# A change to a kernel

A Trainium2 kernel in Tile. Each change is traced through the code before it is run; then its result is given, and at the end why.

## The inputs

From the reference program:

~~~python
D_MODEL = 1024
BATCH = 1
SEQ = 256
DEPTH = 2
CHUNK = 128
EPS = 1e-6
A_GROUPS = 4
A_GROUP_DIM = 128
A_WIDTH = A_GROUPS * A_GROUP_DIM
B_HEADS = 4
B_KEY_DIM = 64
B_VAL_DIM = 128
B_QK_WIDTH = B_HEADS * B_KEY_DIM
B_V_WIDTH = B_HEADS * B_VAL_DIM
B_GATE_RANK = 16
B_GATE_NORMALIZER = 16.0
EVEN_SPLITS = (A_WIDTH, A_WIDTH, B_QK_WIDTH, B_QK_WIDTH, B_GATE_RANK, B_V_WIDTH, B_V_WIDTH)
EVEN_IN = sum(EVEN_SPLITS)
EVEN_MIX_WIDTH = A_WIDTH + B_V_WIDTH
C_HEADS = 16
C_HEAD_DIM = 64
C_WIDTH = C_HEADS * C_HEAD_DIM
ODD_SPLITS = (C_WIDTH, C_WIDTH, C_WIDTH, C_WIDTH, C_HEADS)
ODD_IN = sum(ODD_SPLITS)
D_FF_DENSE = 2816
N_EXPERTS = 8
TOP_K = 2
D_FF_EXPERT = 3584
N_EVEN = (DEPTH + 1) // 2
N_ODD = DEPTH // 2
kernel_name = "hybrid_gmlp_gla_fox_moe_trunk"
_drawn_inputs = setup_inputs
def setup_inputs(seed: int = 0) -> dict:
    key = jax.random.key(seed)
    ks = iter(jax.random.split(key, 32))
    f32 = jnp.float32
    def nrm(shape, scale):
        return jax.random.normal(next(ks), shape, f32) * scale
    def gain(shape):
        return 1.0 + 0.05 * jax.random.normal(next(ks), shape, f32)
    d = D_MODEL
    return {
        "x": jax.random.normal(next(ks), (BATCH, SEQ, d), f32),
        "even_norm_mix": gain((N_EVEN, d)),
        "even_w_in": nrm((N_EVEN, d, EVEN_IN), d ** -0.5),
        "even_gate_up": nrm((N_EVEN, B_GATE_RANK, B_QK_WIDTH), B_GATE_RANK ** -0.5),
        "even_gate_bias": nrm((N_EVEN, B_QK_WIDTH), 0.1),
        "even_w_s": nrm((N_EVEN, A_GROUPS, CHUNK, CHUNK), CHUNK ** -0.5),
        "even_b_s": 1.0 + 0.1 * jax.random.normal(next(ks), (N_EVEN, A_GROUPS, CHUNK), f32),
        "even_ln_g": gain((N_EVEN, A_WIDTH)),
        "even_ln_b": nrm((N_EVEN, A_WIDTH), 0.02),
        "even_head_g": gain((N_EVEN, B_HEADS, B_VAL_DIM)),
        "even_w_o": nrm((N_EVEN, EVEN_MIX_WIDTH, d), EVEN_MIX_WIDTH ** -0.5),
        "even_norm_ffn": gain((N_EVEN, d)),
        "even_ffn_w1": nrm((N_EVEN, d, D_FF_DENSE), d ** -0.5),
        "even_ffn_w3": nrm((N_EVEN, d, D_FF_DENSE), d ** -0.5),
        "even_ffn_w2": nrm((N_EVEN, D_FF_DENSE, d), D_FF_DENSE ** -0.5),
        "odd_norm_mix": gain((N_ODD, d)),
        "odd_w_in": nrm((N_ODD, d, ODD_IN), d ** -0.5),
        "odd_forget_bias": 2.0 + 0.5 * jax.random.normal(next(ks), (N_ODD, C_HEADS), f32),
        "odd_q_g": gain((N_ODD, C_HEAD_DIM)),
        "odd_k_g": gain((N_ODD, C_HEAD_DIM)),
        "odd_w_o": nrm((N_ODD, C_WIDTH, d), C_WIDTH ** -0.5),
        "odd_norm_ffn": gain((N_ODD, d)),
        "odd_router": nrm((N_ODD, d, N_EXPERTS), d ** -0.5),
        "odd_exp_w1": nrm((N_ODD, N_EXPERTS, d, D_FF_EXPERT), d ** -0.5),
        "odd_exp_w3": nrm((N_ODD, N_EXPERTS, d, D_FF_EXPERT), d ** -0.5),
        "odd_exp_w2": nrm((N_ODD, N_EXPERTS, D_FF_EXPERT, d), D_FF_EXPERT ** -0.5),
        "final_norm": gain((d,)),
    }
def setup_inputs(seed=0):
    import zlib
    import numpy as np
    out = dict(_drawn_inputs(seed))
    spreads = {}
    factors = {'even_ln_b': 3.491, 'odd_q_g': 4.599, 'odd_k_g': 4.676}
    for name, (base, spread) in spreads.items():
        noise = np.random.default_rng([zlib.crc32(name.encode()), seed]).standard_normal(out[name].shape)
        drawn = base * np.exp(spread * noise) if base else spread * noise
        out[name] = __import__('jax').numpy.asarray(drawn.astype(out[name].dtype))
    for name, factor in factors.items():
        out[name] = (out[name] * factor).astype(out[name].dtype)
    return out
~~~

## The kernel

This version passes the check below. Parts that the changes do not touch are left out, as marked.

~~~python
import numpy as np
from contextlib import ExitStack
import concourse.bass as bass
import concourse.tile as tile
from concourse import mybir
from concourse.bass import ds
F32 = mybir.dt.float32
F32R = mybir.dt.float32r
BF16 = mybir.dt.bfloat16
U32 = mybir.dt.uint32
I32 = mybir.dt.int32
AF = mybir.ActivationFunctionType
OP = mybir.AluOpType
AX = mybir.AxisListType
# ... lines 15 to 20 stand in the diff
def shape_constants():
    c = np.zeros((128, C_N), np.float32)
    v = np.zeros((128, E_N), np.float32)
# ... lines 24 to 29 left out
    for i, m in enumerate(LEVELS):
# ... lines 31 to 34 left out
        tt = (r // m) * 2 * m + m + r % m
# ... lines 36 to 42 left out
def body(tc, A, out):
    nc = tc.nc
    V, S, T, G = nc.vector, nc.scalar, nc.tensor, nc.gpsimd
    ctx = ExitStack()
    with ctx:
        perm = ctx.enter_context(tc.tile_pool(name="perm", bufs=1))
        rawp = ctx.enter_context(tc.tile_pool(name="rawp", bufs=RAW_A))
        sp = ctx.enter_context(tc.tile_pool(name="sp", bufs=SPB))
        sm = ctx.enter_context(tc.tile_pool(name="sm", bufs=2))
        psum = ctx.enter_context(tc.tile_pool(name="psum", bufs=1, space=bass.MemoryType.PSUM))
        def P_mm():
            return psum.tile([128, 512], F32, name="mm", tag="mm", bufs=4)
        def P_tr():
            return psum.tile([128, 512], F32, name="tr", tag="tr", bufs=2)
        def P_y():
            return psum.tile([128, 512], F32, name="y", tag="y", bufs=2)
        big = ctx.enter_context(tc.tile_pool(name="big", bufs=1))
        x = perm.tile([128, 2, D], F32, name="x")
        xsrc = A["x"].rearrange("o (a p) d -> p (o a) d", p=128)
        ident = perm.tile([128, 128], F32, name="ident")
        G.memset(ident, 0.0)
        G.affine_select(ident, ident, pattern=[[-1, 128]], base=0, channel_multiplier=1,
# ... lines 65 to 75 left out
            return bass.AP(tensor=ap.tensor, offset=ap.offset, ap=[[0, 128], [1, n]])
        def gain(ap, eng=None):
            g = sm.tile([128, D], F32, name="gain", tag="gain", bufs=1)
# ... lines 79 to 84 stand in the diff
            r = raws[count[0] % len(raws)].tile([128, 2048], F32, name="raw", tag="raw")
            count[0] += 1
            return r[:, :k * n].rearrange("p (k n) -> p k n", k=k)
        def load(ap):
            k, n = ap.shape[1], ap.shape[2]
            step = min(k, 2048 // n)
            res = []
            for k0 in range(0, k, step):
                r = raw_tile(step, n)
# ... lines 94 to 99 stand in the diff
                k, n = r.shape[1], r.shape[2]
                step = min(k, 1024 // n)
                for k0 in range(0, k, step):
                    h = sp.tile([128, 1024], F32R, name="wh", tag="wh")
                    l = sp.tile([128, 1024], F32R, name="wl", tag="wl")
# ... lines 105 to 118 stand in the diff
            m = sm.tile([128, 16], F32, name="m", tag="ms")
            V.tensor_scalar(m[:, :n], ss, scale, EPS, op0=OP.mult, op1=OP.add)
            r = sm.tile([128, 16], F32, name="r", tag="rstd")
            G.tensor_tensor(r[:, :n], m[:, :n], nhalf[:, :n], op=OP.pow)
            return r
        def rstd_log(ss, n, scale):
            m = sm.tile([128, 16], F32, name="m", tag="ms")[:, :n]
            V.tensor_scalar(m, ss, scale, EPS, op0=OP.mult, op1=OP.add)
            r = sm.tile([128, 16], F32, name="r", tag="rstd")
# ... lines 128 to 130 left out
            t = sm.tile([128, 16], F32, name="t", tag="rt")[:, :n]
            V.tensor_mul(t, y, y)
            V.tensor_mul(t, t, m)
# ... lines 134 to 149 stand in the diff
                r = rstd_of(ss, 1, 1.0 / D)
            else:
                with tc.issue_after(after.ins):
                    r = rstd_of(ss, 1, 1.0 / D)
            for c in range(2):
                cs = slice(c * 512, (c + 1) * 512)
                yield c, h, V.scalar_tensor_tensor(h[:, cs], x[:, tt, cs], r[:, 0:1], g[:, cs],
                                                   op0=OP.mult, op1=OP.mult)
        def norm_T(g, keep=None):
            hh = perm.tile([128, 8, 256], F32R, name="hTh", tag="hTh")
            hl = perm.tile([128, 8, 256], F32R, name="hTl", tag="hTl")
            after = None
            for tt in range(2):
                ts = slice(tt * 128, (tt + 1) * 128)
                for half, h, after in rms(tt, g, after):
                    ins = to_T(h[:, half * 512:(half + 1) * 512], 4, hh[:, :, ts], hl[:, :, ts], half * 4)
                if keep is not None:
                    keep.append(h)
            if keep is not None:
                keep.append(ins)
            return hh, hl
        def tsl(a, k, tt):
            return (a[0][:, k, tt * 128:(tt + 1) * 128], a[1][:, k, tt * 128:(tt + 1) * 128])
# ... lines 173 to 176 left out
        def proj_g(aT, src, sink, n=512, tt_outer=False):
            w = split(load(src))
            K = len(w)
            ps = [P_mm(), P_mm()]
            if tt_outer:
# ... lines 182 to 194 stand in the diff
            for k in range(8):
                for j in range(nb):
                    wh, wl = (w[k][i][:, j * 128:(j + 1) * 128] for i in range(2))
                    o = ps[j][:, :256]
                    T.matmul(o, wh, aT[0][:, k], start=k == 0, stop=False)
                    T.matmul(o, wh, aT[1][:, k], start=False, stop=False)
                    T.matmul(o, wl, aT[0][:, k], start=False, stop=k == 7)
                    if k == 7:
                        sink(j, o)
                    if j % 2 == 1:
                        yield
        def drain(g):
            for _ in g:
                pass
        def weave(mains, side):
            wait = 0
            for m in mains:
                for _ in m:
                    while side is not None and wait <= 0:
                        wait = next(side, None)
                        if wait is None:
                            side = None
                    wait = (wait or 0) - 1
            if side is not None:
                drain(side)
        def proj(*a, **k):
            drain(proj_g(*a, **k))
        def proj_T(*a, **k):
            drain(proj_T_g(*a, **k))
# ... lines 224 to 237 left out
        def out_proj(mixT, src):
            for c in range(2):
                proj(mixT, wcols(src, c * 512, 512),
                     lambda tt, ps, c=c: add_x(tt, c * 512, 512, ps), tt_outer=True)
        last_silu = None
        def gated(ps1, ps3, n, pool=None):
            nonlocal last_silu
            s1 = (pool or sm).tile([128, 512], F32, name="s1", tag="s1", bufs=2)[:, :n]
            last_silu = S.activation(s1, ps1, AF.Silu)
            V.tensor_mul(s1, ps3, s1)
            return s1
        def dense_ffn(aT, fp):
            w1, w3, w2 = (A[f"even_ffn_w{i}"][0] for i in (1, 3, 2))
            F = w1.shape[1]
            fs = [(0, F % 512)] * (F % 512 > 0) + [(f0, 512) for f0 in range(F % 512, F, 512)]
            def turn(s1, n):
                res = []
                for tt in range(2):
                    fh = fp.tile([128, 4, 128], F32R, name="fh", tag="fh", bufs=2)
                    fl = fp.tile([128, 4, 128], F32R, name="fl", tag="fl", bufs=2)
                    to_T(s1[tt], n // 128, fh, fl, 0)
                    res.append((fh, fl))
                return res
            def down(f0, n, fT):
                w = split(load(w2[f0:f0 + n].rearrange("(k p) n -> p k n", p=128)))
                K = n // 128
# ... lines 264 to 272 stand in the diff
            for i, (f0, n) in enumerate(fs):
                p1, p3 = {}, {}
                g1 = proj_g(aT, wcols(w1, f0, n), p1.__setitem__, n, tt_outer=i == 0)
                for _ in range(9):
                    next(g1)
                if prev is not None:
                    fT = turn(prev[0], prev[2])
                drain(g1)
                if prev is not None:
                    down(prev[1], prev[2], fT)
                proj(aT, wcols(w3, f0, n), p3.__setitem__, n)
                prev = ([gated(p1[tt], p3[tt], n, fp) for tt in range(2)], f0, n)
            down(prev[1], prev[2], turn(prev[0], prev[2]))
        def even_mixer(mx):
# ... lines 287 to 290 left out
            rg = load(wcols(win, 1536, 128))
            rq = load(wcols(win, 1024, 512))
# ... lines 293 to 304 left out
            hT = norm_T(g)
# ... lines 306 to 333 left out
            drain(qk)
# ... lines 335 to 341 left out
            aT = mx.tile([128, 2, 2, 2, 128], F32, name="aT")
# ... lines 343 to 346 left out
            def linear_attention():
# ... lines 348 to 351 left out
                for b in range(2):
                    for c in range(2):
                        for p in range(2):
# ... lines 355 to 360 left out
                            pv = pd.rearrange("p (u t) -> p u t", u=4)
# ... lines 362 to 384 left out
                pt = P_tr()
# ... lines 386 to 390 left out
                for i, m in enumerate(LEVELS):
                    W = mx.tile([128, 2, 2, 128], F32, name="W", tag="W", bufs=2)
                    def lv(ap):
# ... lines 394 to 401 left out
                    for par in range(2):
                        sl = slice(par * 64, (par + 1) * 64)
                        pl = P_y()[:, 0:256]
# ... lines 405 to 500 left out
        def odd_mixer(mx, dram):
# ... lines 502 to 522 left out
                    def turn():
                        pt = P_tr()
                        for j in range(4):
                            T.transpose(pt[:, j * 128:(j + 1) * 128], n[:, j * 128:(j + 1) * 128], ident)
                        pv = pt.rearrange("p (j t) -> p j t", j=4)
                        dv = dst[:, c * 4:(c + 1) * 4, tt * 128:(tt + 1) * 128]
                        if scale is None:
                            S.activation(dv, pv, AF.Copy)
                        else:
                            V.tensor_scalar(dv, pv, scale, None, op0=OP.mult)
# ... lines 533 to 537 left out
            pt = P_tr()
# ... lines 539 to 570 left out
            rs = mx.tile([128, 2, 16], F32, name="rs")
            oall = mx.tile([128, 2, D], F32, name="oall")
            def scores(tt, hs):
                n = 128 * (tt + 1)
                nh = len(hs)
                ps = P_y()
# ... lines 577 to 593 left out
            def turn_p(lg):
                pt = P_tr()
# ... lines 596 to 637 left out
            def finish(tt):
                S.activation(og[:, tt], og[:, tt], AF.Sigmoid)
                for c in range(2):
                    o = og[:, tt, c * 512:(c + 1) * 512]
                    V.tensor_mul(o, oall[:, tt, c * 512:(c + 1) * 512], o)
                    to_T(o, 4, mh[:, :, tt * 128:(tt + 1) * 128], ml[:, :, tt * 128:(tt + 1) * 128], 4 * c)
            weave([proj_g(hT, wcols(win, 3072, 512), sink_og(0))], attention(0, 1, 8))
            last = proj_g(hT, wcols(win, 3584, 512), sink_og(1), tt_outer=True)
            def head():
                for _ in range(8):
                    next(last)
                    yield
            weave([head()], attention(1, 1, 8))
            weave([last], attention(1, 1, 12))
            mh = big.tile([128, 8, 256], F32R, name="fmh", tag="b0")
            ml = big.tile([128, 8, 256], F32R, name="fml", tag="b1")
# ... lines 654 to 656 left out
        def moe(mp):
            ew1, ew3, ew2 = (A[f"odd_exp_w{i}"][0] for i in (1, 3, 2))
            FC = ew1.shape[2] // 512
            def w_of(e, f):
                return (wcols(ew1[e], f * 512, 512), wcols(ew3[e], f * 512, 512),
                        ew2[e, f * 512:(f + 1) * 512].rearrange("(k p) n -> p k n", p=128))
            rw = mp.tile([128, 8, 16], F32R, name="rw")
            S.activation(rw[:, :, 0:8], rr, AF.Copy)
# ... lines 665 to 672 stand in the diff
            i8 = mp.tile([128, 2, 8], U32, name="i8")
            f8 = mp.tile([128, 2, 2], F32, name="f8")
            oh = mp.tile([128, 2, 8], F32, name="oh")
# ... lines 676 to 679 left out
            iota = cst[:, C_IOTA:C_IOTA + 128]
            first = w_of(0, 0)
            l1, l3 = load(first[0]), load(first[1])
            queue = {}
            def q(op, /, *a, **k):
                with ExitStack() as st:
                    for i in queue.values():
                        st.enter_context(tc.issue_after(i))
                    r = op(*a, **k)
                queue[r.ins.engine] = r.ins
# ... lines 690 to 696 stand in the diff
            w1 = []
# ... lines 698 to 704 stand in the diff
                q(V.tensor_scalar, rs[:, tt:tt + 1], rs[:, tt:tt + 1], 1.0 / D, EPS,
# ... lines 706 to 718 stand in the diff
            def lo_h(tt, c):
                ts = slice(tt * 128, (tt + 1) * 128)
# ... lines 721 to 731 stand in the diff
                q(S.activation, wh, l1[i // 2][:, (i % 2) * 2:(i % 2) * 2 + 2], AF.Copy)
                w1.extend((wh[:, j], wl[:, j]) for j in range(2))
            def lo_w(i):
                for j in range(2 * i, 2 * i + 2):
                    q(V.tensor_sub, w1[j][1], l1[i // 2][:, j % 4], w1[j][0].bitcast(F32))
            def route(tt, c):
                if c == 0:
                    pl[tt] = P_mm()[:, 0:16]
                for k in range(4 * c, 4 * c + 4):
                    a = tsl(hT, k, tt)
                    q(T.matmul, pl[tt], a[0], rw[:, k], start=k == 0, stop=False)
                    q(T.matmul, pl[tt], a[1], rw[:, k], start=False, stop=k == 7)
            def top(tt):
                q(V.tensor_reduce, lg[:, tt], pl[tt].rearrange("p (a e) -> p e a", a=2), axis=AX.X, op=OP.add)
                q(V.max, v8[:, tt], lg[:, tt])
                q(V.max_index, i8[:, tt], v8[:, tt], lg[:, tt])
                q(V.tensor_copy, f8[:, tt], i8[:, tt, 0:2])
                q(V.tensor_scalar, oh[:, tt], iota_e, f8[:, tt, 0:1], None, op0=OP.is_equal)
                q(V.scalar_tensor_tensor, maskb[:, tt], iota_e, f8[:, tt, 1:2], oh[:, tt],
                  op0=OP.is_equal, op1=OP.add)
            def place(tt):
                if tt:
                    q(T.matmul, pp[1][:, 0:8], cb[:, 128:256], maskb[:, 0], start=True, stop=False)
                q(T.matmul, pp[tt][:, 0:8], cb[:, 0:128], maskb[:, tt], start=tt == 0, stop=True)
            def position(tt):
                q(V.scalar_tensor_tensor, mask[:, tt], iota_e, f8[:, tt, 1:2], oh[:, tt],
                  op0=OP.is_equal, op1=OP.add)
                q(V.scalar_tensor_tensor, pos[:, tt], pp[tt][:, 0:8], 1.0, mask[:, tt],
                  op0=OP.add, op1=OP.mult)
            def select(tt):
                q(V.tensor_scalar, sel0[:, tt], iota, pos[:, tt, 0:1], None, op0=OP.is_equal)
            def collect(c):
                pt["x", c] = P_tr()
# ... lines 765 to 774 stand in the diff
            def lo_x(c):
                q(V.tensor_sub, xb[1][:, c * 4:c * 4 + 4, 0:128],
                  pt["x", c].rearrange("p (j t) -> p j t", j=4),
                  xb[0][:, c * 4:c * 4 + 4, 0:128].bitcast(F32))
            sel0 = mp.tile([128, 2, 128], F32R, name="sel", tag="sel", bufs=2)
            square(0, 0); square(0, 1); rstd(0); scale(0, 0); scale(0, 1)
            hi_w(0); lo_w(0)
            square(1, 0)
# ... lines 783 to 803 stand in the diff
                e = mp.tile([128, 2], F32, name="e")
                V.tensor_sub(e, v8[:, :, 1], v8[:, :, 0])
                S.activation(e, e, AF.Exp)
                w1 = mp.tile([128, 2], F32, name="w1")
                V.tensor_scalar(w1, e, 1.0, None, op0=OP.add)
                V.reciprocal(w1, w1)
                V.tensor_mul(e, e, w1)
# ... lines 811 to 813 left out
                for tt in range(2):
                    V.scalar_tensor_tensor(gt[:, tt], oh[:, tt], w1[:, tt:tt + 1], gt[:, tt],
                                           op0=OP.mult, op1=OP.add)
                gs = mp.tile([128, 2, 8, 2], F32R, name="gs")
                S.activation(gs[:, :, :, 0], gt, AF.Copy)
# ... lines 819 to 828 left out
            def gather(posm, iota):
                sel = mp.tile([128, 2, 128], F32R, name="sel", tag="sel", bufs=2)
                for tt in range(2):
                    V.tensor_scalar(sel[:, tt], iota, posm[:, tt], None, op0=OP.is_equal)
                par = (slot[0] % 2) * 128
                slot[0] += 1
                xh, xl = (q[:, :, par:par + 128] for q in xb)
                for half in range(2):
                    pg = P_tr()
                    for j in range(4):
# ... lines 839 to 852 stand in the diff
                    T.transpose(pt[:, tt * 128:(tt + 1) * 128], sel[:, tt].bitcast(F32), ident)
                for tt in range(2):
                    T.matmul(pt[:, 256:258], sel[:, tt], gate[:, tt], start=tt == 0, stop=tt == 1)
                sT = mp.tile([128, 256], F32R, name="sT", tag="sT", bufs=2)
                S.activation(sT, pt[:, 0:256], AF.Copy)
                gv = mp.tile([128, 1], F32, name="gv1", tag="gv1", bufs=2)
                V.tensor_reduce(gv, pt[:, 256:258], axis=AX.X, op=OP.add)
# ... lines 860 to 890 stand in the diff
                        ps = P_mm()
# ... lines 892 to 901 stand in the diff
                        w1c, w3c, w2c = w_of(e, f)
# ... lines 903 to 938 stand in the diff
            with ExitStack() as st:
                for i in queue.values():
                    st.enter_context(tc.issue_after(i))
                experts(list(range(8)), w_of, lambda e: pos[:, :, e:e + 1],
                        lambda e: box["gs"][:, :, e], iota, lead)
# ... lines 944 to 946 left out
            with tc.If(over > 128):
                iota2 = mp.tile([128, 128], F32, name="iota2")
                V.tensor_scalar(iota2, iota, 128.0, None, op0=OP.add)
# ... lines 950 to 960 left out
                    experts([0], w_dyn, lambda e: pe, lambda e: ge, iota2)
                final()
# ... lines 963 to 970 stand in the diff
            out_even = even_mixer(mx)
        with tc.tile_pool(name="fp", bufs=1) as fp:
            out_even()
            hT = norm_T(gains[0])
            gains.append(gain(A["odd_norm_mix"]))
            dense_ffn(hT, fp)
        with tc.tile_pool(name="mxo", bufs=1) as mx, \
                tc.tile_pool(name="dram", bufs=1, space=bass.MemoryType.DRAM) as dram:
            with tc.issue_after(last_silu.ins):
                pre = S.preload_act_table_set("natural_log_exp_and_others")
            with tc.issue_after(pre.ins):
# ... lines 982 to 988 stand in the diff
    import concourse.bacc as _bacc
    from concourse.bass_utils import run_bass_kernel_spmd as _run
# ... lines 991 to 1002 left out
    for n, a in arrays.items():
        aps[n] = nc.dram_tensor(n, a.shape, F32, kind="ExternalInput").ap()
# ... lines 1005 to 1012 left out
~~~

## The check

Each version is built for the chip and then run in the instruction-level simulator with its race detector on. The run must end, and the outputs must be finite and agree with the reference within bounds. A version can fail by a data race, a semaphore race, a deadlock, NaN or inf, wrong values, a read of memory that it has not written, or a refusal by the build. The simulator fills memory that was never written with NaN and refuses most reads of bytes that still belong to an earlier tile. Tile gives a tile its slot at its first write; tiles of one tag take their slots in the order in which the code first writes them, while other ready work may be reordered; a deadlock over slots is found when the kernel is built. The race detector takes semaphore waits and drains, with what follows from them, as order. Queue order serves between TensorE's matmuls and transposes, except in the row-tile case below; on another engine it does not order a compute instruction's write after an earlier compute instruction's read, whatever the distance. It also counts as data races, when nothing orders them, two engines on one PSUM bank and 32-partition quadrant, reads included; two matmuls from different row tiles of one tiling mode into one bank and quadrant; and two Pool instructions in which different Q7 cores both read or both write the same 16 partitions, the cores being counted from each operand's start partition. A wait on an engine's compute instruction covers its earlier compute instructions. Most reads of SBUF or PSUM bytes last written under another tensor's name are refused, padding included.

## Change 1, to the kernel above

~~~diff
--- before.py
+++ after.py
@@ -15,6 +15,7 @@
 D = 1024
 EPS = 1e-6
 RAW_A, RAW_B, SPB = 4, 8, 5
+ND = 2
 LEVELS = (64, 32, 16, 8, 4, 2, 1)
 C_TRI, C_STRICT, C_ONES, C_IOTA, C_EI, C_N = 0, 128, 256, 384, 512, 520
 E_U, E_LM, E_N = 0, 1152, 1152 + 448
@@ -79,6 +80,10 @@
             (eng or nc.gpsimd).dma_start(g, bcast(ap, D))
             return g
         gains = []
+        class Extra:
+            @staticmethod
+            def tile(shape, dtype, name, tag):
+                return big.tile(shape, dtype, name=name, tag="b1")
         raws = [rawp] * RAW_A
         count = [0]
         def raw_tile(k, n):
@@ -94,6 +99,7 @@
                 nc.sync.dma_start(r, ap[:, k0:k0 + step])
                 res.append(r)
             return res
+        subs = []
         def split(rs):
             res = []
             for r in rs:
@@ -105,14 +111,18 @@
                     hv = h[:, :step * n].rearrange("p (k n) -> p k n", k=step)
                     lv = l[:, :step * n].rearrange("p (k n) -> p k n", k=step)
                     S.activation(hv, r[:, k0:k0 + step], AF.Copy)
-                    V.tensor_sub(lv, r[:, k0:k0 + step], hv.bitcast(F32))
+                    subs.append(V.tensor_sub(lv, r[:, k0:k0 + step], hv.bitcast(F32)).ins)
                     for j in range(step):
                         res.append((hv[:, j], lv[:, j]))
             return res
-        def mm3(ps, a, w, start, stop):
-            T.matmul(ps, a[0], w[0], start=start, stop=False)
-            T.matmul(ps, a[0], w[1], start=False, stop=False)
-            T.matmul(ps, a[1], w[0], start=False, stop=stop)
+        mms = [None]
+        def mm3(group):
+            for ps, a, w, start, stop in group:
+                T.matmul(ps, a[0], w[0], start=start, stop=False)
+                mms[0] = T.matmul(ps, a[1], w[0], start=False, stop=False).ins
+                yield
+            for ps, a, w, start, stop in group:
+                T.matmul(ps, a[0], w[1], start=False, stop=stop)
         def wcols(ap, c0, n):
             return ap[:, c0:c0 + n].rearrange("(k p) n -> p k n", p=128)
         def rstd_of(ss, n, scale):
@@ -134,16 +144,20 @@
             V.tensor_scalar(t, t, -0.5, 1.5, op0=OP.mult, op1=OP.add)
             V.tensor_mul(y, y, t)
             return r
-        def to_T(src, n, dst_h, dst_l, d0):
+        def to_T(src, n, dst_h, dst_l, d0, after=None):
             pt = P_tr()
             for j in range(n):
                 T.transpose(pt[:, j * 128:(j + 1) * 128], src[:, j * 128:(j + 1) * 128], ident)
             pv = pt[:, :n * 128].rearrange("p (j t) -> p j t", j=n)
             hv, lv = dst_h[:, d0:d0 + n], dst_l[:, d0:d0 + n]
             a = S.activation(hv, pv, AF.Copy)
+            if after is not None:
+                with tc.issue_after(after):
+                    return a, V.tensor_sub(lv, pv, hv.bitcast(F32))
             return a, V.tensor_sub(lv, pv, hv.bitcast(F32))
-        def rms(tt, g, after=None):
-            h = sm.tile([128, D], F32, name="h", tag="h")
+        def rms(tt, g, after=None, h=None):
+            if h is None:
+                h = sm.tile([128, D], F32, name="h", tag="h")
             ss = sm.tile([128, 1], F32, name="ss", tag="ss")
             S.activation(h, x[:, tt], AF.Square, accum_out=ss)
             if after is None:
@@ -182,13 +196,16 @@
                 order = [(k, tt) for tt in range(2) for k in range(K)]
             else:
                 order = [(k, tt) for k in range(K) for tt in range(2)]
-            for i, (k, tt) in enumerate(order):
-                mm3(ps[tt][:, :n], tsl(aT, k, tt), w[k], k == 0, k == K - 1)
-                if k == K - 1:
-                    sink(tt, ps[tt][:, :n])
-                if i == 5:
+            size = 2 if tt_outer else 4
+            for i in range(0, 2 * K, size):
+                group = order[i:i + size]
+                yield from mm3([(ps[tt][:, :n], tsl(aT, k, tt), w[k], k == 0, k == K - 1)
+                                for k, tt in group])
+                for k, tt in group:
+                    if k == K - 1:
+                        sink(tt, ps[tt][:, :n])
+                if i <= 4 < i + size:
                     flush()
-                yield
         def proj_T_g(aT, rs, sink, nb=4):
             w = split(rs)
             ps = [P_mm() for _ in range(nb)]
@@ -264,9 +281,9 @@
                 for tt in range(2):
                     y = [P_y(), P_y()]
                     for k in range(K):
-                        for c in range(2):
-                            mm3(y[c], (fT[tt][0][:, k], fT[tt][1][:, k]),
-                                tuple(q[:, c * 512:(c + 1) * 512] for q in w[k]), k == 0, k == K - 1)
+                        drain(mm3([(y[c], (fT[tt][0][:, k], fT[tt][1][:, k]),
+                                    tuple(q[:, c * 512:(c + 1) * 512] for q in w[k]), k == 0, k == K - 1)
+                                   for c in range(2)]))
                     for c in range(2):
                         add_x(tt, c * 512, 512, y[c])
             prev = None
@@ -665,8 +682,7 @@
             V.tensor_sub(rw[:, :, 8:16], rr, rw[:, :, 0:8].bitcast(F32))
             cb = mp.tile([128, 256], BF16, name="cb")
             V.tensor_copy(cb, cst[:, C_STRICT:C_STRICT + 256])
-            hn = (big.tile([128, 2, D], F32R, name="hnh", tag="b0"),
-                  big.tile([128, 2, D], F32R, name="hnl", tag="b1"))
+            hn = [sm.tile([128, D], F32, name="hn", tag="h") for _ in range(2)]
             iota_e = cst[:, C_EI:C_EI + 8]
             lg = mp.tile([128, 2, 8], F32, name="lgt")
             v8 = mp.tile([128, 2, 8], F32, name="v8")
@@ -690,7 +706,6 @@
                 return r
             hT = (perm.tile([128, 8, 256], F32R, name="hTh", tag="hTh"),
                   perm.tile([128, 8, 256], F32R, name="hTl", tag="hTl"))
-            h = [sm.tile([128, D], F32, name="h", tag="h") for _ in range(2)]
             ss = mp.tile([128, 2, 2], F32, name="ss2")
             rs = mp.tile([128, 2], F32, name="rs2")
             pt, pl = {}, {}
@@ -698,7 +713,7 @@
             def half(c):
                 return slice(c * 512, (c + 1) * 512)
             def square(tt, c):
-                q(S.activation, h[tt][:, half(c)], x[:, tt, half(c)], AF.Square,
+                q(S.activation, hn[tt][:, half(c)], x[:, tt, half(c)], AF.Square,
                   accum_out=ss[:, tt, c:c + 1])
             def rstd(tt):
                 q(V.tensor_tensor, rs[:, tt:tt + 1], ss[:, tt, 0:1], ss[:, tt, 1:2], op=OP.add)
@@ -706,13 +721,13 @@
                   op0=OP.mult, op1=OP.add)
                 q(G.tensor_tensor, rs[:, tt:tt + 1], rs[:, tt:tt + 1], nhalf[:, 0:1], op=OP.pow)
             def scale(tt, c):
-                q(V.scalar_tensor_tensor, h[tt][:, half(c)], x[:, tt, half(c)], rs[:, tt:tt + 1],
+                q(V.scalar_tensor_tensor, hn[tt][:, half(c)], x[:, tt, half(c)], rs[:, tt:tt + 1],
                   gains[2][:, half(c)], op0=OP.mult, op1=OP.mult)
             def turn_h(tt, c):
                 pt[tt, c] = P_tr()
                 for j in range(4):
                     q(T.transpose, pt[tt, c][:, j * 128:(j + 1) * 128],
-                      h[tt][:, (c * 4 + j) * 128:(c * 4 + j + 1) * 128], ident)
+                      hn[tt][:, (c * 4 + j) * 128:(c * 4 + j + 1) * 128], ident)
             def hi_h(tt, c):
                 q(S.activation, hT[0][:, c * 4:c * 4 + 4, tt * 128:(tt + 1) * 128],
                   pt[tt, c].rearrange("p (j t) -> p j t", j=4), AF.Copy)
@@ -721,11 +736,6 @@
                 q(V.tensor_sub, hT[1][:, c * 4:c * 4 + 4, ts],
                   pt[tt, c].rearrange("p (j t) -> p j t", j=4),
                   hT[0][:, c * 4:c * 4 + 4, ts].bitcast(F32))
-            def hi_n(tt):
-                q(S.activation, hn[0][:, tt], h[tt], AF.Copy)
-            def lo_n(tt, c):
-                q(V.tensor_sub, hn[1][:, tt, half(c)], h[tt][:, half(c)],
-                  hn[0][:, tt, half(c)].bitcast(F32))
             def hi_w(i):
                 wh = sp.tile([128, 1024], F32R, name="wh", tag="wh").rearrange("p (k n) -> p k n", k=2)
                 wl = sp.tile([128, 1024], F32R, name="wl", tag="wl").rearrange("p (k n) -> p k n", k=2)
@@ -765,10 +775,31 @@
                 for j in range(4):
                     k = c * 4 + j
                     for tt in range(2):
-                        for i in range(2):
-                            q(T.matmul, pt["x", c][:, j * 128:(j + 1) * 128],
-                              hn[i][:, tt, k * 128:(k + 1) * 128], sel0[:, tt],
-                              start=tt + i == 0, stop=tt + i == 2)
+                        q(T.matmul, pt["x", c][:, j * 128:(j + 1) * 128],
+                          hn[tt][:, k * 128:(k + 1) * 128], sel0[:, tt].bitcast(F32),
+                          start=tt == 0, stop=tt == 1)
+            def dense(tt, k):
+                if k == 0:
+                    pl["d", tt] = P_mm()
+                a, w = tsl(hT, k, tt), w1[k]
+                q(T.matmul, pl["d", tt], a[0], w[0], start=k == 0, stop=False)
+                q(T.matmul, pl["d", tt], a[0], w[1], start=False, stop=False)
+                q(T.matmul, pl["d", tt], a[1], w[0], start=False, stop=k == ND - 1)
+            def hi_d(tt):
+                q(S.activation, fs[:, tt, 0], pl["d", tt], AF.Copy)
+            def lo_d(tt):
+                q(V.tensor_sub, fs[:, tt, 1], pl["d", tt], fs[:, tt, 0].bitcast(F32))
+            def up_first():
+                ps = P_mm()
+                for tt in range(2):
+                    for i in range(2):
+                        T.matmul(ps, sel0[:, tt], fs[:, tt, i], start=tt + i == 0, stop=False)
+                for k in range(ND, 8, 2):
+                    drain(mm3([(ps, (cur0[0][:, i], cur0[1][:, i]), w1[i], False, i == 7)
+                               for i in (k, k + 1)]))
+                    if k == 4:
+                        yield ps
+                yield ps
             def hi_x(c):
                 q(S.activation, xb[0][:, c * 4:c * 4 + 4, 0:128],
                   pt["x", c].rearrange("p (j t) -> p j t", j=4), AF.Copy)
@@ -783,21 +814,25 @@
             turn_h(0, 0); turn_h(0, 1)
             hi_h(0, 0); square(1, 1); hi_h(0, 1)
             lo_h(0, 0); rstd(1); lo_h(0, 1)
-            route(0, 0); route(0, 1)
+            route(0, 0); dense(0, 0); route(0, 1)
             scale(1, 0); scale(1, 1)
-            hi_n(0)
+            hi_w(1)
             turn_h(1, 0); turn_h(1, 1)
-            hi_h(1, 0); hi_h(1, 1); lo_n(0, 0); lo_h(1, 0); lo_h(1, 1)
+            dense(0, 1)
+            top(0)
+            hi_h(1, 0); hi_h(1, 1); lo_h(1, 0); lo_h(1, 1)
             route(1, 0); route(1, 1)
-            hi_n(1)
-            top(0); lo_n(0, 1); place(0); lo_n(1, 0)
+            fs = big.tile([128, 2, 2, 512], F32R, name="fs", tag="b0")
+            hi_d(0); lo_d(0)
+            dense(1, 0); dense(1, 1)
+            top(1); place(0); place(1); hi_w(2)
             position(0); select(0)
-            top(1); place(1); hi_w(1); hi_w(2)
-            lo_n(1, 1); position(1); select(1)
+            position(1); select(1)
             xb = (perm.tile([128, 8, 256], F32R, name="xbh", tag="hTh"),
                   perm.tile([128, 8, 256], F32R, name="xbl", tag="hTl"))
+            hi_d(1); lo_d(1)
             collect(0); collect(1)
-            lo_w(1); hi_x(0); lo_x(0); lo_w(2); hi_x(1); lo_x(1); hi_w(3); lo_w(3)
+            lo_w(1); hi_x(0); hi_w(3); hi_x(1); lo_x(0); lo_w(2); lo_x(1); lo_w(3)
             gains.append(gain(A["final_norm"]))
             cur0 = (xb[0][:, :, 0:128], xb[1][:, :, 0:128], sel0)
             def gates():
@@ -839,14 +874,13 @@
                         k = half * 4 + j
                         o = pg[:, j * 128:(j + 1) * 128]
                         for tt in range(2):
-                            for q in range(2):
-                                T.matmul(o, hn[q][:, tt, k * 128:(k + 1) * 128], sel[:, tt],
-                                         start=tt + q == 0, stop=tt + q == 2)
+                            T.matmul(o, hn[tt][:, k * 128:(k + 1) * 128], sel[:, tt].bitcast(F32),
+                                     start=tt == 0, stop=tt == 1)
                     pv = pg.rearrange("p (j t) -> p j t", j=4)
                     S.activation(xh[:, half * 4:half * 4 + 4], pv, AF.Copy)
                     V.tensor_sub(xl[:, half * 4:half * 4 + 4], pv,
                                  xh[:, half * 4:half * 4 + 4].bitcast(F32))
-                return xh, xl, sel
+                    yield xh, xl, sel
             def back(sel, gate):
                 pt = P_tr()
                 for tt in range(2):
@@ -860,31 +894,31 @@
                 return sT, gv
             def up(w, a):
                 ps = P_mm()
-                for k in range(8):
-                    mm3(ps, (a[0][:, k], a[1][:, k]), w[k], k == 0, k == 7)
-                    if k == 4:
-                        yield ps
+                for k in range(0, 8, 2):
+                    for j, _ in enumerate(mm3([(ps, (a[0][:, i], a[1][:, i]), w[i], i == 0, i == 7)
+                                               for i in (k, k + 1)])):
+                        if (k, j) == (4, 1):
+                            yield ps
                 yield ps
-            def turn(s1):
+            def turn(s1, after):
                 fh = mp.tile([128, 4, 128], F32R, name="fh", tag="fh", bufs=1)
                 fl = mp.tile([128, 4, 128], F32R, name="fl", tag="fl", bufs=1)
-                to_T(s1, 4, fh, fl, 0)
+                to_T(s1, 4, fh, fl, 0, after)
                 return fh, fl
-            def down(y, fT, w2c, first, last):
-                w = split(load(w2c))
+            def down(y, fT, w, first, last):
                 for k in range(4):
-                    for c in range(2):
-                        mm3(y[c], (fT[0][:, k], fT[1][:, k]),
-                            tuple(q[:, c * 512:(c + 1) * 512] for q in w[k]),
-                            first and k == 0, last and k == 3)
+                    drain(mm3([(y[c], (fT[0][:, k], fT[1][:, k]),
+                                tuple(q[:, c * 512:(c + 1) * 512] for q in w[k]),
+                                first and k == 0, last and k == 3) for c in range(2)]))
             def scatter(y, sT, gv):
-                yh = sm.tile([128, D], F32R, name="yh", tag="h")
-                yl = sm.tile([128, D], F32R, name="yl", tag="h")
+                yb = big.tile([128, 2, D], F32R, name="yb", tag="b0")
+                yh, yl = yb[:, 0], yb[:, 1]
                 for c in range(2):
                     cs = slice(c * 512, (c + 1) * 512)
                     S.activation(yh[:, cs], y[c], AF.Copy, scale=gv)
                     V.scalar_tensor_tensor(yl[:, cs], y[c], gv, yh[:, cs].bitcast(F32),
                                            op0=OP.mult, op1=OP.subtract)
+                yield
                 for tt in range(2):
                     for c in range(2):
                         cs = slice(c * 512, (c + 1) * 512)
@@ -892,10 +926,11 @@
                         T.matmul(ps, sT[:, tt * 128:(tt + 1) * 128], yh[:, cs], start=True, stop=False)
                         T.matmul(ps, sT[:, tt * 128:(tt + 1) * 128], yl[:, cs], start=False, stop=True)
                         add_x(tt, c * 512, 512, ps)
+                        yield
             def experts(es, w_of, posm, gate, iota, lead=None):
                 steps = [(e, f) for e in es for f in range(FC)]
-                nxt = cur0 if lead is not None else gather(posm(es[0]), iota)
-                cur, prev, y, pend = None, None, None, None
+                nxt = cur0 if lead is not None else list(gather(posm(es[0]), iota))[-1]
+                cur, prev, y, side, pick = None, None, None, iter(()), None
                 for i in range(len(steps) + 1):
                     if i < len(steps):
                         e, f = steps[i]
@@ -903,36 +938,45 @@
                         if f == 0:
                             cur = nxt
                         if i == 0 and lead is not None:
-                            wa, wb = w1, split(l3)
+                            wb = split(l3)
+                            u1 = up_first()
                         else:
-                            wa, wb = split(load(w1c)), None
-                        u1 = up(wa, cur[:2])
+                            wb = None
+                            u1 = up(split(load(w1c)), cur[:2])
+                    if prev is not None:
+                        s1, p3, pf, pw2, pbk = prev
+                        with tc.issue_after(subs[-1]):
+                            V.tensor_mul(s1, p3, s1)
+                        w2 = split(load(pw2))
+                    if i < len(steps):
                         p1 = next(u1)
                         if i == 0 and lead is not None:
                             lead()
                     if prev is not None:
-                        fT = turn(prev[0])
+                        with tc.issue_after(mms[0]):
+                            fT = turn(s1, subs[-3])
                     if i < len(steps):
                         drain(u1)
                         if f == 0:
                             bk = back(cur[2], gate(e))
                     if prev is not None:
-                        pf, pw2, pbk = prev[1:]
                         if pf == 0:
                             y = [P_y(), P_y()]
-                        down(y, fT, pw2, pf == 0, pf == FC - 1)
+                        down(y, fT, w2, pf == 0, pf == FC - 1)
                         if pf == FC - 1:
-                            pend = (y, *pbk)
+                            side = scatter(y, *pbk)
                     if i < len(steps):
                         p3 = next(u3 := up(wb or split(load(w3c)), cur[:2]))
-                        if pend is not None:
-                            scatter(*pend)
-                            pend = None
+                        next(side, None)
+                        if f >= FC - 2 and e != es[-1]:
+                            if f == FC - 2:
+                                pick = gather(posm(es[es.index(e) + 1]), iota)
+                            nxt = next(pick)
                         drain(u3)
-                        if f == FC - 2 and e != es[-1]:
-                            nxt = gather(posm(es[es.index(e) + 1]), iota)
-                        prev = (gated(p1, p3, 512), f, w2c, bk)
-                scatter(*pend)
+                        s1 = sm.tile([128, 512], F32, name="s1", tag="s1", bufs=2)
+                        S.activation(s1, p1, AF.Silu)
+                        prev = (s1, p3, f, w2c, bk)
+                drain(side)
             box = {}
             def lead():
                 box["gs"], box["cint"] = gates()
@@ -963,8 +1007,9 @@
         osrc = out.rearrange("o (a p) d -> p (o a) d", p=128)
         def final():
             after = None
+            hf = big.tile([128, 2, D], F32, name="hf", tag="b0")
             for tt in range(2):
-                for c, h, after in rms(tt, gains[3], after):
+                for c, h, after in rms(tt, gains[3], after, hf[:, tt]):
                     cs = slice(c * 512, (c + 1) * 512)
                     nc.sync.dma_start(osrc[:, tt, cs], h[:, cs])
         with tc.tile_pool(name="mx", bufs=1) as mx:
@@ -982,7 +1027,7 @@
                 out_odd = odd_mixer(mx, dram)
         with tc.tile_pool(name="mp", bufs=1) as mp, tc.tile_pool(name="rawq", bufs=RAW_B) as rawq:
             out_odd()
-            raws[:] = [rawq] * RAW_B + [rawp] * RAW_A
+            raws[:] = [rawq] * RAW_B + [rawp] * RAW_A + [Extra]
             count[0] = 0
             moe(mp)
 def kernel(**inputs):
~~~

### Trace

1. The hunks in diff order.
- `ND = 2`.
- `Extra.tile` draws from `big` tag `b1`.
- `split` records its V subtracts in `subs`.
- `mm3` becomes a generator over a group: all `w[0]` products, then all `w[1]` products. `mms[0]` records the latest T instruction before each yield.
- `to_T` and `rms` get optional arguments.
- `proj_g` works in groups of 4 (2 when `tt_outer`); the dense `down` in groups of 2.
- `hn` becomes two F32 tiles of `sm` tag `h`, replacing b0/b1 and the separate `h`. `hi_n` and `lo_n` go.
- `collect` uses fp32 matmuls. New `dense`, `hi_d`, `lo_d`, `up_first` and `fs` (b0). The prologue is reordered.
- `gather` and `scatter` become generators. `yb` and `hf` sit in b0.
- `experts` delays the gate product to the next step and moves the w2 split ahead of `u1`. `raws` grows to 13 entries.

2. Flags in `mm3`. For K = 8, not `tt_outer`, the first group is (0,0),(0,1),(1,0),(1,1). Each bank's first product has `start=k == 0`, everything later in it has start False, and the stop sits on the `w[1]` product of k = 7. `range(0, 16, 4)` covers 0, 4, 8, 12. `if i <= 4 < i + size` is true once for size 4 (i = 4) and once for size 2 (i = 4), so `flush` runs once. Each member yields once, so there are 16 yields as before. A start inside a group clears only its own bank, and each `ps[tt]` is a full bank.

3. Yield positions. `head()` takes 8 steps of `last`, which is `tt_outer`. Formerly `sink(0)` ran before yield 8. Now yield 8 comes inside the group i = 6, before its `w[1]` products and its sink. Could something read `og[:, 0]` in between? `finish` writes `mh`, and `mh = big.tile(...)` is assigned only after both weaves, so it cannot be called earlier. `weave([last], ...)` then resumes and sinks. One mm bank stays held through the attention tail, as it already was during that weave. The body of `attention` is left out.
   In `dense_ffn`, 9 of the 16 steps are followed by `drain(g1)`, so p1 is filled before `gated`.

4. `hn` on tag `h`, 2 buffers. Both are held for all of `moe`. Would another `h` tile then wait for ever? `scatter` now uses `yb`, `final` passes `hf[:, tt]`, and `norm_T` calls come before. No printed line in `moe` asks for tag `h`.
   Writers: `square` writes both halves of `hn[tt]`, then `scale` overwrites both. Only T reads afterwards.

5. fp32 matmuls. `hn[tt]` is F32 and `sel0[:, tt].bitcast(F32)` is F32, so both operands have one dtype. lhsT is [128,128], rhs is [128,128], and the output is 128 columns of a bank. `start=tt == 0, stop=tt == 1` closes each j before the next starts, so clearing the bank's bits does no harm to finished columns; per the Trainium skill's PSUM page a start clears bits, not data. Values are h times 0/1, as before.

6. `dense` data. `dense(0,0)` reads `w1[0]`. `hi_w(0)` extended the list with entries 0 and 1, `lo_w(0)` wrote their low parts, and `lo_h(0,0)` wrote hT blocks 0 to 3. With ND = 2, k = 0 starts and k = 1 stops. `fs[:, tt, 0/1]` holds 2·2·512·4 = 8192 bytes, the size of a b0 tile.
   `up_first`: 4 products of `sel0` with `fs`, only the first with start, yield the selected rows of h·w1 over features 0 to 255. Then k = 2, 4, 6 add `w1[2..7]`, stopping at i = 7. Blocks 0 and 1 are counted once. It yields at k = 4 and at the end, which matches `p1 = next(u1)` and `drain(u1)`.

7. Prologue queues under `q`.
- T: turn_h(0,·), route(0,0), dense(0,0), route(0,1), turn_h(1,·), dense(0,1), route(1,·), dense(1,·), place(0), place(1), collect.
- S: square(0,·), hi_w(0), square(1,0), hi_h(0,0), square(1,1), hi_h(0,1), hi_w(1), hi_h(1,·), hi_d(0), hi_w(2), hi_d(1), hi_x(0), hi_w(3), hi_x(1).
- V: rstd(0) (its V part), scale(0,·), lo_w(0), lo_h(0,0), rstd(1) (its V part), lo_h(0,1), scale(1,·), top(0), lo_h(1,·), lo_d(0), top(1), position/select, lo_d(1), lo_w(1), lo_x(0), lo_w(2), lo_x(1), lo_w(3).
   Is there a cycle? mm slots: pl0, d0, pl1, d1 fill four. `up_first` needs one more, and top(0) frees pl0. tr: turn_h(1,0) needs hi_h and lo_h(0,0), both earlier; collect(0) needs lo_h(1,0), earlier. place(1) needs top(1), which needs only route(1). Every edge points backward. Where `pp` lives is left out. With `place(1)` now before `position(0)`, one shared bank would still keep pp[0]'s finished data, unless the columns coincide; `pp[tt]` are distinct objects.
   `xb` reuses the tags of `hT`. The last hT readers, dense(1,1) and route(1,1), precede `hi_x(0)` through collect, and Tile orders the release.

8. The wh/wl ring, 5 buffers. At i = 0: w1 takes tiles 1 to 4, wb 5 to 8. Tile 6 needs tile 1 free, whose readers are `dense` only. Tile 7 needs w1[2..3], read in `up_first`, which does not use wb.
   Middle step: w1 #1..#4, then w2 #1..#4 are split before `next(u1)` is traced. w2 #2 needs w1 #1, read in group k = 0 of `u1`, which depends on nothing in w2.
   `turn(s1, subs[-3])`: subs[-3] is w2 #2's subtract, and `mms[0]` is the k = 5 product, after group 0 is complete. The transposes wait for that product and the subtract for w2 #2, so no loop forms.
   `V.tensor_mul(s1, p3, s1)` follows w1 #4's subtract, which needs the previous w3 tiles freed by `u3`; `u3` does not need that product.
   Last trip, i = len(steps): subs[-1] is the last w3 subtract and subs[-3] is w2's. Both exist.

9. mm and y banks. Per step: p1 (freed by Silu), p3 (freed by the delayed product), p1 of the next step, and one scatter bank freed by `add_x`. Four suffice. y: the first `next(side)` at f = 0 reads both y banks into `yb`; new y tiles are first written at f = 1.

10. `scatter` pacing. Five yields: f = 0 (yb) and f = 1..4 (one product each). With FC = 7 it ends before it is replaced. sT/gv have 2 buffers: e and e+1 live together, and e+2 comes after e is done. At the very end `drain(side)` runs all of it. `yb` in b0 follows `fs`, whose last reader is `up_first`.

11. `gather`. f = 5 makes `pick` and fills half 0; f = 6 fills half 1. Both precede `cur = nxt` at f = 0. The parity half being written is not the one `cur` reads, provided `slot` starts as in the unchanged, left-out line. In the If, `list(gather(...))[-1]` runs both halves.

12. `Extra`. [128, 2048] F32 is 8 KiB, as is b1. It first occurs as raw number 13. b1's old user `fml` is read in `out_odd()`, traced before. Each moe load fills 4·512 or 2·1024 = 2048 columns, so no padding is read.

13. `hf` in b0: Square writes each `hf[:, tt]` before the scaling, and the DMAs read it afterwards. When `final()` runs again inside the If, it is a new tile behind the releases. S and V both read the `d` banks, but `lo_d` needs `fs` from `hi_d`, so a wait separates them. No PSUM operand reaches Pool.

14. Weighing. No certain fault was found. The riskiest new access is the w2 split ahead of `u1` in a ring of 5, tied to `subs[-3]`; `to_T(s1, 4, fh, fl, 0, after)` under `mms[0]` follows group k = 0, which frees the slot that w2 #2 needs. The remaining doubt is slot pressure in left-out lines. A pass is forecast.

Verdict before the run: it passes the check (chance of passing: 85 in 100).

### Result

The version passed the check.

## Why change 1 passed

A near version deadlocked:

~~~text
DeadlockException: Deadlock detected!
Tile h_12702 (needed by I-12704, InstActivation from kernel.py::153) is waiting for a slot of tag 'h' (without tag= or offset=, a tile's tag is its name) of pool 'sm' (bufs=2); all of that tag's slots are held by hn_3912, hn_3913.
If the tiles on a line above must be live at the same time, raise bufs= for their tag or give some of them another tag.
  line 1031, in kernel: with tile.TileContext(nc) as tc:
~~~

From that version to this one (the hunks that bear on the fault; 12 others are left out):

~~~diff
--- before.py
+++ after.py
@@ -147,7 +152,11 @@
             hv, lv = dst_h[:, d0:d0 + n], dst_l[:, d0:d0 + n]
             a = S.activation(hv, pv, AF.Copy)
+            if after is not None:
+                with tc.issue_after(after):
+                    return a, V.tensor_sub(lv, pv, hv.bitcast(F32))
             return a, V.tensor_sub(lv, pv, hv.bitcast(F32))
-        def rms(tt, g, after=None):
-            h = sm.tile([128, D], F32, name="h", tag="h")
+        def rms(tt, g, after=None, h=None):
+            if h is None:
+                h = sm.tile([128, D], F32, name="h", tag="h")
             ss = sm.tile([128, 1], F32, name="ss", tag="ss")
             S.activation(h, x[:, tt], AF.Square, accum_out=ss)
@@ -986,6 +1008,7 @@
         def final():
             after = None
+            hf = big.tile([128, 2, D], F32, name="hf", tag="b0")
             for tt in range(2):
-                for c, h, after in rms(tt, gains[3], after):
+                for c, h, after in rms(tt, gains[3], after, hf[:, tt]):
                     cs = slice(c * 512, (c + 1) * 512)
                     nc.sync.dma_start(osrc[:, tt, cs], h[:, cs])
~~~

The easy break is tag `h` of pool `sm`, which has `bufs=2`. `hn = [sm.tile([128, D], F32, name="hn", tag="h") for _ in range(2)]` takes both slots. `gather` still reads `hn[tt]` in the experts under `tc.If(over > 128)`. Any other `h` tile that must be written before those reads can never get a slot.

This version asks for none. `rms` allocates only under `if h is None`, and `final` passes `hf[:, tt]` from `hf = big.tile([128, 2, D], F32, name="hf", tag="b0")`. `scatter` uses `yb`, also in b0, and the `norm_T` calls printed come before `moe`.

The near version called `rms(tt, gains[3], after)`, so each call took a new `h`. Its message names exactly that: `h_12702`, needed by an InstActivation (the Square), waits for tag `h` held by `hn_3912, hn_3913`. A likely reason the holders never left is that a `final()` is traced before the If whose gather reads `hn`; lines 944 to 946 are left out. The rule, that a tile waits until a slot of its tag is free and that a cycle fails the build, comes from the message and the stated check.

The other lines of change 1 (grouped `mm3`, early w2 split, generators) ran clean in the simulator on the paths that the run took; no run on a chip is shown.

The trace in hindsight. Step 4 decided it, with step 13 for `hf`: it asked whether another `h` tile would wait for ever and closed that with `hf[:, tt]` and `yb`, the near version's very fault. Two slips. Step 8, "whose readers are `dense` only": `lo_w(0)` also reads the high part, and `up_first` does not. Step 10, "one product each": each later yield follows two `T.matmul` calls. Neither changes a conclusion. Steps 3, 7 and 11 rested partly on left-out lines (attention's body, where `pp` lives, the start of `slot`); the pass settles those for the simulator, and the build, which found no deadlock over slots, settles the slot-pressure doubt of step 14.

To carry over. When a change parks long-lived tiles in all slots of a shared tag, list every later request for that tag, including helpers such as `rms` called from the final step, and check that each now draws elsewhere or comes after the last read, and after the If too where, as here, the tiles are written before it and read inside.
